# A change to a kernel

A Trainium2 kernel in raw Bass. Each change is traced through the code before it is run; then its result is given, and at the end why.

## The inputs

From the reference program:

~~~python
D_MODEL = 1024
BATCH = 1
SEQ = 256
DEPTH = 4
DEC_BATCH = 8
DEC_SEQ = 1
PAST_LEN = 1024
PAGE_SIZE = 128
N_MIXERS = 3
PLE_DIM = 256
D_FF = 4 * D_MODEL
NORM_EPS = 1e-6
CONV_W = 4
SSD_EXPAND = 2
SSD_D_INNER = SSD_EXPAND * D_MODEL
SSD_HEAD_DIM = 64
SSD_HEADS = SSD_D_INNER // SSD_HEAD_DIM
SSD_GROUPS = 8
SSD_STATE = 128
SSD_CONV_DIM = SSD_D_INNER + 2 * SSD_GROUPS * SSD_STATE
SSD_IN_DIM = SSD_D_INNER + SSD_CONV_DIM + SSD_HEADS
SSD_CHUNK = 128
MOBA_HEADS = 8
MOBA_HEAD_DIM = D_MODEL // MOBA_HEADS
MOBA_BLOCK = 256
MOBA_TOPK = 3
MOBA_QBLOCK = 8
LRU_WIDTH = D_MODEL
LRU_BLOCKS = 8
LRU_BLOCK_W = LRU_WIDTH // LRU_BLOCKS
LRU_C = 8.0
N_SSD_LAYERS = (DEPTH + 2) // 3
N_MOBA_LAYERS = (DEPTH + 1) // 3
N_LRU_LAYERS = DEPTH // 3
N_PAGES = PAST_LEN // PAGE_SIZE
N_POOL_PAGES = (DEC_BATCH * N_PAGES * 5) // 4
kernel_name = 'ssd_moba_rglru_hybrid_step'
~~~

The reference program's inputs, by name, type and shape:

~~~text
x_prompt: float32 [1, 256, 1024]
x_sample: float32 [8, 1, 1024]
state_ssd_conv: float32 [2, 8, 3, 4096]
state_ssd: float32 [2, 8, 32, 64, 128]
cache_k: float32 [1, 80, 128, 8, 128]
cache_v: float32 [1, 80, 128, 8, 128]
page_table: int32 [8, 8]
state_lru_conv: float32 [1, 8, 3, 1024]
state_lru: float32 [1, 8, 1024]
p_prompt: float32 [4, 1, 256, 256]
p_sample: float32 [4, 8, 1, 256]
norm_mix: float32 [4, 1024]
norm_mlp: float32 [4, 1024]
norm_ple: float32 [4, 1024]
norm_final: float32 [1024]
ssd_w_in: float32 [2, 1024, 6176]
ssd_conv_w: float32 [2, 4, 4096]
ssd_conv_b: float32 [2, 4096]
ssd_dt_bias: float32 [2, 32]
ssd_a_log: float32 [2, 32]
ssd_d: float32 [2, 32]
ssd_norm: float32 [2, 2048]
ssd_w_out: float32 [2, 2048, 1024]
moba_w_qkv: float32 [1, 1024, 3072]
moba_w_o: float32 [1, 1024, 1024]
lru_w_in: float32 [1, 1024, 2048]
lru_conv_w: float32 [1, 4, 1024]
lru_conv_b: float32 [1, 1024]
lru_w_a: float32 [1, 8, 128, 128]
lru_b_a: float32 [1, 8, 128]
lru_w_x: float32 [1, 8, 128, 128]
lru_b_x: float32 [1, 8, 128]
lru_lambda: float32 [1, 1024]
lru_w_out: float32 [1, 1024, 1024]
mlp_w_up: float32 [4, 1024, 4096]
mlp_w_down: float32 [4, 4096, 1024]
ple_w_proj: float32 [4, 256, 1024]
ple_w_gate: float32 [4, 1024, 1024]
~~~

## The kernel

This version passes the check below. Parts that the changes do not touch are left out, as marked.

~~~python
from contextlib import ExitStack
import concourse.bass as bass
from concourse import mybir
F32 = mybir.dt.float32
F32R = mybir.dt.float32r
I32 = mybir.dt.int32
BF16 = mybir.dt.bfloat16
ALU = mybir.AluOpType
ACT = mybir.ActivationFunctionType
AX = mybir.AxisListType.X
ds = bass.ds
P = 128
D = 1024
KT = D // P
SEQ = 256
NB = 8
T = SEQ + NB
# ... lines 18 to 25 left out
HEADS = 32
GROUPS = 8
# ... lines 28 to 53 left out
def build_trunk(nc, t_in, t_out):
# ... lines 55 to 57 left out
    with ctx:
        def sb(name, shape, dt=F32):
            return ctx.enter_context(nc.sbuf_tensor(name, shape, dt))
        def sem(name):
            return ctx.enter_context(nc.semaphore(name))
# ... lines 63 to 70 left out
        eo2 = sums[0:HEADS, 2, 0:2]
        grow = sums[0:GROUPS].rearrange("p a t -> p (a t)")[:, 0:GROUPS * P]
        ident = sb("ident", [P, P])
        ones = sb("ones", [P, P])
        zeros = sb("zeros", [P, 64])
# ... lines 76 to 80 left out
        colA = sb("colA", [P, 104])
# ... lines 82 to 84 left out
        hsm = sb("hsm", [HEADS, 6])
        evenodd = sb("evenodd", [HEADS, P])
        pairsel = sb("pairsel", [HEADS, XT])
# ... lines 88 to 95 left out
        ctx.enter_context(nc.sbuf_tensor("arena", [P, arena_bytes // 4 - 8], F32))
# ... lines 97 to 117 left out
        xg = at("xg", [P, KT, T], x0)
        xH = at("xH", [P, KT, T], x0 + KT * TILE_B, F32R)
        xL = at("xL", [P, KT, T], x0 + 2 * KT * TILE_B, F32R)
        A0, _ = row(0, [("xrow", [P, 2, D]), ("xrow8", [NB, D]), ("rowA", [104, P]), ("rowB", [96, P]),
                        ("rowC", [P, P]), ("rowD", [P, P]), ("rowE", [64, P])])
        Z, _ = row(0, [("zs", [P, XT, T]), ("xbc", [P, CT, T])])
# ... lines 124 to 137 left out
        S, _ = row(o1, [("spre", [P, CT, NB]), ("acum", [HEADS, SEQ])])
        xth, _ = row(o2, [("xth0", [P, 4, T]), ("xth1", [P, 4, T])])
        spl, o4 = row(o1 + 16384, [(f"sp{k}", [HEADS, T]) for k in range(6)])
        dte_, _ = row(o4, [("dte", [HEADS, SEQ]), ("vals", [HEADS, 17]), ("bvec", [HEADS, 2])])
        hv_, o5 = row(o1 + 33024, [("wdt", [P, KT, HEADS]), ("R", [HEADS, XT, 17]), ("dt", [HEADS, T]), ("dA", [HEADS, T])])
# ... lines 143 to 149 stand in the diff
        ysp, _ = row(XT * TILE_B, [("yH", [P, XT, T], F32R), ("yL", [P, XT, T], F32R)])
        M, m1 = row(0, [("qkv", [P, 3 * MH, T]), ("att", [P, KT, T]), ("rowS", [NB, 3, D])])
        pg, m2 = row(m1, [(f"pg{j}", [P, MH, P]) for j in range(PAGES)])
# ... lines 153 to 186 left out
        G = [ctx.enter_context(nc.psum_tensor(f"G{p}", [P, 2, 512], F32)) for p in range(2)]
        A = [ctx.enter_context(nc.psum_tensor(f"A{p}", [P, 2, 512], F32)) for p in range(2)]
        bank = [A[0][:, 0, :], A[0][:, 1, :], A[1][:, 0, :], A[1][:, 1, :],
                G[0][:, 0, :], G[0][:, 1, :], G[1][:, 0, :], G[1][:, 1, :]]
# ... lines 191 to 195 left out
        s_xg, s_xh, s_xl = sem("s_xg"), sem("s_xh"), sem("s_xl")
        s_ssq, s_var, s_std = sem("s_ssq"), sem("s_var"), sem("s_std")
        s_stored = sem("s_stored")
        s_const, s_load, s_load2, s_tp0 = sem("s_const"), sem("s_load"), sem("s_load2"), sem("s_tp0")
# ... lines 200 to 213 left out
        s_rT, s_bd, s_acH, s_crT, s_crH, s_cr = sem("s_rT"), sem("s_bd"), sem("s_acH"), sem("s_crT"), sem("s_crH"), sem("s_cr")
# ... lines 215 to 226 left out
        s_x, s_h = [sem(f"s_x{c}") for c in range(2)], sem("s_h")
# ... lines 228 to 309 left out
        def _(sp):
# ... lines 311 to 329 left out
                sp.dma_start(raw[r % 4][:], src.rearrange("(k p) n -> p k n", p=P)).then_inc(s_raw[r % 4], 16)
            outs = [0]
            def store(dst, src):
                outs[0] += 1
# ... lines 334 to 342 stand in the diff
                    loads(stage[i, "xbc"])
                    loads(stage[i, "z"])
                    out = stage[i, "ssd_out"]
                    load_one(out, 0)
# ... lines 347 to 421 left out
        def _(pe):
            mm = nc.tensor.matmul
            def tr(out, in_, k):
                return nc.tensor.transpose(out, in_, ident[0:k, 0:k])
            def norm_sum(n):
                pe.wait_ge(s_ssq, n + 1)
                mm(bank[0][:, 0:T], ones[:], ssq[:, 0, :], start=True, stop=False)
                mm(bank[0][:, 0:T], ones[:], ssq[:, 1, :], start=False, stop=True).then_inc(s_var, 1)
            def project(st, act_h, act_l, norm=None, ready=None, after=None, pairs=None, peel=False):
                kq_n = st["kq"]
                U = unroll_of(st)
                def body(it):
                    for u in range(U):
# ... lines 435 to 445 left out
                        for m, k in order:
# ... lines 447 to 454 left out
                            o = G[p][:, m, 0:T]
                            mm(o, whi[u % 2][:, k, w], act_h[:, x, :], start=first, stop=False)
                            mm(o, wlo[u % 2][:, k, w], act_h[:, x, :], start=False, stop=False)
                            done = mm(o, whi[u % 2][:, k, w], act_l[:, x, :], start=False, stop=last)
                        done.then_inc(s_mm, 1)
                        if norm is not None and is_first(it) and u == 0:
                            norm_sum(norm)
                        if after:
                            after(it, u)
                sweep(nc.tensor, st, body, peel=peel or norm is not None or pairs is not None)
# ... lines 465 to 483 stand in the diff
                tr(bank[2][:, 0:128], A0["rowC"][:], P)
                tr(bank[2][:, 128:256], A0["rowD"][:], P)
                tr(bank[2][:, 256:320], A0["rowE"][:], 64).then_inc(s_tp0, 1)
            def ssd(i, q):
                def conv_state(it, u):
                    if q == 0 and is_first(it) and u == 0:
                        factor_rows()
                    if is_first(it) and u == 1:
                        pe.wait_ge(s_ev, 1)
                        pe.wait_ge(s_wdt, 16 * (q + 1))
                        for k in range(KT):
                            t_ = mm(bank[1][0:HEADS, 0:T], hv_["wdt"][:, k, :], xg[:, k, :], start=(k == 0), stop=(k == KT - 1))
# ... lines 496 to 499 left out
                    for k in range(CT):
                        t_ = tr(bank[2 + k // 16][:, (k % 16) * 24:(k % 16 + 1) * 24],
# ... lines 502 to 505 left out
                def columns(it, u):
# ... lines 507 to 509 left out
                    for c in range(2):
                        tr(bank[2][:, c * HEADS:(c + 1) * HEADS], hv_["dt"][:, c * P:(c + 1) * P], HEADS)
                        tr(bank[2][:, (2 + c) * HEADS:(3 + c) * HEADS], S["acum"][:, c * P:(c + 1) * P], HEADS)
                        tr(bank[2][:, (4 + c) * HEADS:(5 + c) * HEADS], dte_["dte"][:, c * P:(c + 1) * P], HEADS)
                    mm(bank[3][:, 0:XT * 17], evenodd[:], hv_["R"][:].rearrange("h i v -> h (i v)"), start=True, stop=True)
                    for k in range(2):
                        t_ = mm(bank[1][HEADS * k:HEADS * (k + 1), 0:SEQ], ident[0:HEADS, 0:HEADS], S["acum"][:], start=True, stop=True)
                    t_.then_inc(s_dt6, 1)
                project(stage[i, "z"], xH, xL, after=columns, peel=True)
# ... lines 519 to 525 stand in the diff
                        for r in range(2):
                            mm(bank[4 + p][:, r * SEQ:(r + 1) * SEQ], sel(2 * p + r), hv2["acHL"][:],
                               start=(r == 0), stop=False, skip_group_check=True)
                        mm(bank[4 + p].rearrange("p (r t) -> p r t", r=2)[:, :, 0:P], identB[:], past[:].unsqueeze(1).to_broadcast([P, 2, P]),
# ... lines 530 to 532 left out
                    for r in range(4):
                        mm(bank[6][:, r * P:(r + 1) * P], sel(r), hv2["acHL"][:, P:SEQ], start=(r == 0), stop=False, skip_group_check=True)
                    mm(bank[6].rearrange("p (r t) -> p r t", r=4), identB[:], past[:].unsqueeze(1).to_broadcast([P, 4, P]),
                       start=False, stop=True, skip_group_check=True).then_inc(s_ar, 1)
                def columns_of(g):
# ... lines 538 to 541 left out
                    for c in range(2):
                        for t in range(2):
                            tr(bank[0][:, (2 * c + t) * P:(2 * c + t + 1) * P], xbc[:, 2 * g + t, c * P:(c + 1) * P], P)
                        t_ = tr(bank[1][:, c * P:(c + 1) * P], xbc[:, XT + g, c * P:(c + 1) * P], P)
                    t_.then_inc(s_tp, 1)
                def products(g):
                    if g:
                        pe.wait_ge(s_M, GROUPS * q + g)
                    mm(bank[2][:, 0:SEQ], xbc[:, XT + g, 0:P], xbc[:, 24 + g, 0:SEQ], start=True, stop=True)
                    mm(bank[2][:, SEQ:3 * P], xbc[:, XT + g, P:SEQ], xbc[:, 24 + g, P:SEQ], start=True, stop=True).then_inc(s_cb, 1)
                def back(g):
# ... lines 553 to 557 left out
                    for r in range(4):
                        half, c0 = slice(64 * (r % 2), 64 * (r % 2) + 64), (r // 2) * SEQ
                        mm(bank[3][half, c0:c0 + SEQ], xd[:, 0, r, :], w[:, r, 0:SEQ], start=True, stop=False)
                        t_ = mm(bank[3][half, c0 + P:c0 + SEQ], xd[:, 1, r, :], w[:, r, SEQ:3 * P], start=False, stop=True)
# ... lines 562 to 566 left out
                    for t in range(2):
                        for c in range(2):
                            t_ = mm(bank[7][:, t * P:(t + 1) * P], xde[:, c, 2 * t:2 * t + 2, :].rearrange("s r p -> s (r p)"),
# ... lines 570 to 578 left out
                tr(bank[3][:, 0:P], smp["xq"][:, 0, :], P)
                tr(bank[3][:, P:SEQ], smp["xq"][:, 1, :], P).then_inc(s_rT, 1)
                columns_of(1)
                exponents(1)
                for g in range(GROUPS):
                    if g + 1 < GROUPS:
                        products(g + 1)
                    else:
                        pe.wait_ge(s_exp, 3 * GROUPS * (q + 1))
                        for k in range(GROUPS):
                            t_ = tr(bank[4 + k // 4][0:NB, (k % 4) * P:(k % 4 + 1) * P], xbc[:, 24 + k, S_], P)
# ... lines 590 to 594 left out
                def outer(k, e):
# ... lines 596 to 598 left out
                    for c in range(2):
                        o, blk = bank[4 + 2 * e + c], slice(8 * e + 4 * c, 8 * e + 4 * c + 4)
                        bh, bl = (t[:, blk, :].rearrange("p i n -> p (i n)") for t in (bdH, bdL))
                        mm(o, smp["xmH"][:, k, :], bh, start=True, stop=False)
                        mm(o, smp["xmL"][:, k, :], bh, start=False, stop=False)
                        t_ = mm(o, smp["xmH"][:, k, :], bl, start=False, stop=True)
                    t_.then_inc(s_bb, 1)
                def spread(k):
                    if k:
                        pe.wait_ge(s_con, NB * q + k)
                    sel = hv2["id2"][0:NB, k:k + 1].to_broadcast([NB, P])
                    for a in range(2):
                        mm(bank[a], sel, smp["crH"][:, a * 512:(a + 1) * 512], start=True, stop=False)
                        t_ = mm(bank[a], sel, smp["crL"][:, a * 512:(a + 1) * 512], start=False, stop=True)
                    t_.then_inc(s_cc, 1)
                def norm_part(g):
                    pe.wait_ge(s_gq, GROUPS * q + g + 1)
                    for t in range(2):
                        t_ = mm(bank[2][0:GROUPS, 0:SEQ], gsel[:, g, :], xbc[:, 2 * g + t, 0:SEQ],
# ... lines 618 to 636 left out
                for g in range(GROUPS):
                    t_ = mm(bank[4 + g // 2][:, (g % 2) * SEQ:(g % 2 + 1) * SEQ], ident[0:GROUPS, g:g + 1].to_broadcast([GROUPS, P]),
                            hv2["grs"][:], start=True, stop=True)
# ... lines 640 to 642 left out
                ysv = hv2["ys"][:].rearrange("p (g e) b -> p g e b", e=2)
                for e in range(2):
                    t_ = mm(bank[3][:, 0:GROUPS * NB], ones[:], ysv[:, :, e, :], start=(e == 0), stop=(e == 1))
# ... lines 646 to 656 left out
            def moba():
# ... lines 658 to 697 left out
                def shares_T(f):
# ... lines 699 to 702 left out
                    mm(o[:, 256:288], ones[0:32, :], ms["dg"][:], start=True, stop=True).then_inc(s_sT, 1)
                def front(hh):
# ... lines 705 to 711 left out
                    mm(score_bank[:, P:3 * P], qkv[:, hh, P:SEQ], qkv[:, 8 + hh, 0:SEQ], start=True, stop=True).then_inc(s_mtp, 1)
# ... lines 713 to 797 left out
            def lru():
# ... lines 799 to 807 left out
                def gates(n):
# ... lines 809 to 814 left out
                    mm(A[n % 2][:, 1, 0:T], L["wax"][:, 8 + n, :], L["xc"][:, n, :], start=True, stop=True).then_inc(s_lg, 1)
# ... lines 816 to 823 left out
                def rows(it, u):
# ... lines 825 to 827 left out
                    for k in range(KT):
                        tr(A[0][0:LAST, k // 4, (k % 4) * P:(k % 4 + 1) * P], L["XR"][:, k, 256:256 + LAST], P)
                    for k in range(KT):
                        t_ = tr(A[1][0:9, k // 4, (k % 4) * P:(k % 4 + 1) * P], L["hs"][:, k, 255:T], P)
                    t_.then_inc(s_loT, 1)
                project(stage[2, "lru_out"], lo_["oH"], lo2["oL"], after=rows, pairs=mix_count(1))
            def mlp_ple(i):
# ... lines 835 to 837 left out
                for k in range(2):
                    for c in range(2):
                        tr(A[0][:, k, c * P:(c + 1) * P], ml["prow"][:, c, k * P:(k + 1) * P], P)
                    t_ = tr(A[0][:, k, SEQ:T], ml["prow8"][:, k * P:(k + 1) * P], NB)
# ... lines 842 to 847 left out
                def proj(u):
# ... lines 849 to 852 left out
                    for m in range(2):
                        for k in range(2):
                            t_ = mm(A[(u + 1) % 2][:, m, 0:T], ml["wp"][:, k, (2 * u + m) * P:(2 * u + m + 1) * P],
# ... lines 856 to 872 left out
            def final_T(r, o, c):
                pe.wait_ge(s_fin, r + 1)
                for k in (2 * r, 2 * r + 1):
                    half = slice((k % 4) * P, (k % 4 + 1) * P)
                    if c < 2:
                        t_ = tr(o[:, k // 4, half], fin["yfin"][:, k, c * P:(c + 1) * P], P)
                    else:
                        t_ = tr(o[0:NB, k // 4, half], fin["yfin"][:, k, SEQ:T], P)
# ... lines 881 to 883 left out
            for r in range(3):
                final_T(r, G[last_bank - 1], 0)
                final_T(r, A[1], 2)
            pe.wait_ge(s_ev, stage[DEPTH - 1, "gate"]["c0"] + 4)
            for r in range(3):
                final_T(r, G[last_bank], 1)
# ... lines 890 to 892 left out
            for c, (t0, m) in enumerate(((0, P), (P, P), (SEQ, NB))):
                for a in range(4):
                    t_ = mm(bank[0][0:m, c:c + 1], sums[:, a, t0:t0 + m], ones[:, 0:1], start=(a == 0), stop=(a == 3))
            t_.then_inc(s_var, 1)
            final_T(3, G[last_bank - 1], 0)
            final_T(3, A[1], 2)
            final_T(3, G[last_bank], 1).then_inc(s_tp0, 1)
        @block.scalar
        def _(act):
            fn = nc.scalar.activation
            def split(st, it, u):
# ... lines 904 to 910 left out
                fn(whi[u % 2][:], raw[(u + 2) % 4][:], ACT.Copy).then_inc(s_hi, 1)
# ... lines 912 to 926 left out
            def high(n, r):
                if n == 3 * DEPTH:
                    return
                act.wait_ge(s_xg, r + (4 * n + 1))
                fn(split_input(n)[0][:, ds(r * 2, 2), :], xg[:, ds(r * 2, 2), :], ACT.Copy).then_inc(s_xh, 1)
            def splits_out(st, n, after=None):
# ... lines 933 to 940 left out
                            high(n, r)
                        if after:
                            after(it, u)
                sweep(nc.scalar, st, body, peel=after is not None)
            def stored(i):
                act.wait_ge(s_stored, i + 1)
            at_row = 0
            for name in ("norm_mix", "norm_mlp", "norm_ple"):
                act.dma_start(A0["rowA"][at_row:at_row + 32, :], t_in[name].rearrange("i (k p) -> (i k) p", p=P)).then_inc(s_load, 16)
                at_row += 32
            act.dma_start(A0["rowA"][96:104, :], t_in["norm_final"].rearrange("(k p) -> k p", p=P)).then_inc(s_load, 16)
            def square_of(m, u):
                act.wait_ge(s_xg, 4 * (3 * m) + u + 1)
# ... lines 954 to 956 left out
            act.wait_ge(s_const, 1)
            fn(rstd[:, 0:1], epsc[:, 0:1], ACT.Sqrt)
            act.wait_ge(s_raw[0], 16)
# ... lines 960 to 972 stand in the diff
                xbc, zs, seq = Z["xbc"], Z["zs"], slice(0, SEQ)
                c0 = stage[i, "xbc"]["c0"]
                def tap(r, u):
# ... lines 976 to 981 left out
                    fn(S["rawlast"][:, ds(r * 2, 2), :], S[f"T{u % 2}"][:, :, SEQ:SEQ + LAST], ACT.Copy).then_inc(s_last, 1)
                    if isinstance(r, int) and r == 3:
                        act.wait_ge(s_cT, q + 1)
                        for a in range(2):
                            f = fn(cstT["stT"][:, 16 * a:16 * a + 16, :], bank[2 + a][:, 0:384].rearrange("p (t s) -> p t s", s=24), ACT.Copy)
# ... lines 987 to 993 left out
                act.wait_ge(s_dtV, 2 * q + 2)
                fn(dte_["vals"][:, 8:16], hv_["dA"][:, SEQ:T], ACT.Exp)
                fn(dte_["dte"][:], S["acum"][:], ACT.Exp, scale=-1.0, bias=S["acum"][:, SEQ - 1:SEQ]).then_inc(s_dtA, 1)
# ... lines 997 to 1002 stand in the diff
                def silus(r, u):
                    b = u % 2
                    act.wait_ge(s_ev, r + (z0 + 1))
# ... lines 1006 to 1011 left out
                for r in range(8):
                    if 0 < r < 7:
                        split(z, r // 4, r % 4)
# ... lines 1015 to 1021 stand in the diff
                    if g >= 2:
                        act.wait_ge(s_st, GROUPS * q + g - 1)
                    fn(grp[f"btm{g % 2}"][:], bank[1][:, 0:SEQ].rearrange("s (c n) -> s c n", c=2), ACT.Copy).then_inc(s_btm, 1)
                def decays(g):
# ... lines 1026 to 1028 left out
                    for p in range(2):
                        act.wait_ge(s_ar, 3 * n + p + 1)
                        for r in range(2):
                            h = 4 * g + 2 * p + r
                            f = fn(seg[:, 2 * p + r, 0:SEQ], bank[4 + p][:, r * SEQ:(r + 1) * SEQ], ACT.Exp, bias=hv2["tm"][:, 2, h:h + 1])
                        f.then_inc(s_exp, 1)
                    act.wait_ge(s_ar, 3 * n + 3)
                    for r in range(4):
                        h = 4 * g + r
                        f = fn(seg[:, r, SEQ:3 * P], bank[6][:, r * P:(r + 1) * P], ACT.Exp, bias=hv2["tm"][:, 3, h:h + 1])
                    f.then_inc(s_exp, 1)
                def state_out(g):
# ... lines 1041 to 1044 left out
                    fn(grp[f"stout{b}"][:], bank[7][:, 0:SEQ].rearrange("p (t n) -> p t n", t=2), ACT.Copy).then_inc(s_sev, 1)
# ... lines 1046 to 1053 left out
                fn(smp["crH"][:], G[0][0:NB].rearrange("b a n -> b (a n)"), ACT.Copy).then_inc(s_crH, 1)
                state_out(GROUPS - 1)
                def sample(k):
                    for t in range(XT):
                        f = fn(stx[k][:, t, :], stx[k][:, t, :], ACT.Copy, scale=hv2["hv"][:, t, 8 + k:9 + k])
# ... lines 1059 to 1061 left out
                for k in range(NB):
# ... lines 1063 to 1067 left out
                    if k == 5:
                        act.wait_ge(s_gv, 2 * q + 1)
                        fn(hv2["grs"][:], bank[2][0:GROUPS, 0:SEQ], ACT.Sqrt, scale=1.0 / 256, bias=epsc[0:GROUPS, 0:1]).then_inc(s_gr, 1)
                act.wait_ge(s_gv, 2 * q + 2)
                fn(hv2["grn"][:].rearrange("p g b -> p (g b)"), bank[3][:, 0:GROUPS * NB], ACT.Sqrt, scale=1.0 / 256,
                   bias=epsc[:, 0:1]).then_inc(s_gr, 1)
                for g in range(GROUPS):
                    act.wait_ge(s_yn, GROUPS * q + g + 1)
                    fn(ysp["yH"][:, 2 * g:2 * g + 2, :], zs[:, 2 * g:2 * g + 2, :], ACT.Copy).then_inc(s_yh, 1)
                def conv_rows(it, u):
                    if is_first(it) and u in (1, 2):
                        for k in range(4):
                            act.wait_ge(s_orT, 8 * q + 4 * (u - 1) + k + 1)
                            half = slice((4 * u + k - 4) * 512, (4 * u + k - 3) * 512)
                            fn(orow["orow"][:, half], bank[k][0:LAST, :], ACT.Copy).then_inc(s_orE, 1)
                splits_out(stage[i, "ssd_out"], 3 * i + 1, after=conv_rows)
            def moba():
                def query_rows(j, src):
                    act.wait_ge(s_rowT, j + 1)
                    fn(M["rowS"][:, j, :], src[0:NB].rearrange("b a n -> b (a n)"), ACT.Copy).then_inc(s_row, 1)
                def key_sums(t):
                    n, j = t // PAGES, t % PAGES
                    act.wait_ge(s_km, t + 1)
                    for hh in range(4):
                        f = fn(pg[f"pg{j}"][:, hh, :], pg[f"pg{j}"][:, hh, :], ACT.Copy, accum_out=ms[f"sq{n % 2}"][:, j, hh:hh + 1])
# ... lines 1093 to 1099 left out
                query_rows(1, G[0])
                query_rows(2, G[1])
                def exponentials(f):
                    act.wait_ge(s_sR, f + 1)
                    o = (G[0], A[1])[f]
# ... lines 1105 to 1114 left out
                def turned(hh):
# ... lines 1116 to 1118 left out
                    fn(mh[f"pt{hh % 2}"][:], pt_bank[:, 0:3 * P], ACT.Copy).then_inc(s_mpt, 1)
                def summed(n):
                    act.wait_ge(s_vd, 4 * PAGES * (n + 1))
                    fn(vO[n][:].rearrange("p h d -> p (h d)"), A[n][:].rearrange("p a n -> p (a n)"), ACT.Copy).then_inc(s_vo, 1)
# ... lines 1123 to 1146 left out
                fn(ao["oH"][:, :, 0:SEQ], M["att"][:, :, 0:SEQ], ACT.Copy).then_inc(s_mixh, 1)
                summed(1)
                act.wait_ge(s_att, 2)
                fn(ao["oH"][:, :, SEQ:T], M["att"][:, :, SEQ:T], ACT.Copy).then_inc(s_mixh, 1)
                splits_out(stage[1, "wo"], 4)
            def lru():
# ... lines 1153 to 1193 left out
                for n, s4 in enumerate(halves):
                    act.wait_ge(s_ly, n + 1)
                    fn(lo_["oH"][:, s4], xc[:, s4], ACT.Copy).then_inc(s_mixh, 1)
                split(st, 1, 3)
                def rows(it, u):
# ... lines 1199 to 1201 left out
                    fn(L["lrow"][:], A[0][0:LAST].rearrange("p a n -> p (a n)"), ACT.Copy).then_inc(s_loE, 1)
                    fn(L["hrow"][:], A[1][0:9].rearrange("p a n -> p (a n)"), ACT.Copy).then_inc(s_loE, 1)
                splits_out(stage[2, "lru_out"], 7, after=rows)
            def mlp_ple(i):
                stored(i)
                c0 = stage[i, "up"]["c0"]
                def square(r, u):
# ... lines 1209 to 1212 left out
                    fn(ml[f"rl{b}"][:], G[b][:, :, 0:T], ACT.Relu).then_inc(s_ev, 1)
# ... lines 1214 to 1245 left out
                    lru()
                mlp_ple(i)
            act.wait_ge(s_var, 3 * DEPTH + 1)
# ... lines 1249 to 1255 stand in the diff
        def _(pool):
            gp = nc.gpsimd
            gp.memset(ident[:], 0.0)
            gp.memset(ones[:], 1.0)
            gp.memset(zeros[:], 0.0)
# ... lines 1261 to 1268 left out
            gp.affine_select(out=ident[:], in_=ident[:], compare_op=ALU.not_equal, fill=1.0, base=0,
# ... lines 1270 to 1277 left out
            def squares(n):
                for r in range(4):
                    pool.wait_ge(s_xg, 4 * n + r + 1)
# ... lines 1281 to 1301 left out
            def ssd(i, q):
# ... lines 1303 to 1325 left out
                for k in range(3):
                    gp.tensor_tensor(cp[:, k], taps[:, :, :, k], colC[:, q, k * CT:(k + 1) * CT].unsqueeze(2).to_broadcast([P, CT, NB]), ALU.mult)
                pool.drain()
                gp.tensor_tensor(cp[:, 0], cp[:, 0], cp[:, 1], ALU.add)
                gp.tensor_tensor(cp[:, 2], cp[:, 2], colE[:, q * CT:(q + 1) * CT].unsqueeze(2).to_broadcast([P, CT, NB]), ALU.add)
# ... lines 1331 to 1333 left out
                def scaled(g):
# ... lines 1335 to 1338 left out
                    for c in range(2):
                        f = gp.tensor_tensor(grp[f"xde{b}"][:, c], grp[f"xd{b}"][:, c],
                                             hv2["tm"][:, 4 + c, 4 * g:4 * g + 4].unsqueeze(2).to_broadcast([P, 4, 64]), ALU.mult)
                    f.then_inc(s_xde, 1)
                def build(j):
                    if j < 2:
                        src, m, o = (hv2["rtH"], hv2["rtL"])[j], mask8[:], (smp["xmH"], smp["xmL"])[j][:]
                        side = 0
                    else:
                        half = slice(8 * (j % 2), 8 * (j % 2) + 8)
                        src, m, o = (hv2["rtH"], hv2["rtL"])[j // 2 - 1], mask16[:, half], (bdH, bdL)[j // 2 - 1][:, half, :]
                        side = 1
                    gp.tensor_tensor(o, src[:, side, :].bitcast(F32).unsqueeze(1).to_broadcast([P, 8, P]),
                                     m.unsqueeze(2).to_broadcast([P, 8, P]), ALU.mult).then_inc(s_bd, 1)
# ... lines 1353 to 1360 left out
            def moba():
                pool.wait_ge(s_ev, stage[1, "qkv"]["c0"])
                pool.dma_start(ptab[:], t_in["page_table"].rearrange("b j -> (b j)").unsqueeze(0)).then_inc(s_load2, 16)
# ... lines 1364 to 1432 left out
            pool.dma_start(A0["rowB"][0:32, :], t_in["lru_conv_w"][0].rearrange("k (j p) -> (k j) p", p=P)).then_inc(s_load2, 16)
            pool.dma_start(A0["rowB"][32:40, :], t_in["lru_conv_b"][0].rearrange("(k p) -> k p", p=P)).then_inc(s_load2, 16)
            pool.dma_start(A0["rowB"][40:48, :], t_in["lru_lambda"][0].rearrange("(k p) -> k p", p=P)).then_inc(s_load2, 16)
            pool.dma_start(A0["rowB"][48:56, :], t_in["lru_b_a"][0]).then_inc(s_load2, 16)
            pool.dma_start(A0["rowB"][56:64, :], t_in["lru_b_x"][0]).then_inc(s_load2, 16)
            pool.dma_start(A0["rowB"][64:96, :], t_in["ssd_norm"].rearrange("q (j p) -> (q j) p", p=P)).then_inc(s_load2, 16)
# ... lines 1439 to 1451 left out
        def _(dve):
# ... lines 1453 to 1495 left out
            def gained(n, r):
                if n == 3 * DEPTH:
                    dve.drain().then_inc(s_xg, 1)
                    for k in (2 * r, 2 * r + 1):
                        f = V.tensor_scalar(fin["yfin"][:, k, :], h[:, k, :], colA[:, 96 + k:97 + k], None, ALU.mult)
# ... lines 1501 to 1504 left out
                for t in range(2):
                    tile = r * 2 + t
                    f = V.tensor_scalar(xg[:, ds(tile, 1), :].rearrange("p o t -> p (o t)"), h[:, ds(tile, 1), :].rearrange("p o t -> p (o t)"),
                                        colA[:, ds(tile + col, 1)], None, ALU.mult)
                f.then_inc(s_xg, 1)
            def low(n, r):
# ... lines 1511 to 1514 left out
                V.tensor_tensor(lo[:, ds(r * 2, 2), :], xg[:, ds(r * 2, 2), :], hi_[:, ds(r * 2, 2), :].bitcast(F32), ALU.subtract).then_inc(s_xl, 1)
# ... lines 1516 to 1532 left out
            def bc(ap, n):
                return ap.unsqueeze(1).to_broadcast([ap.shape[0], n, ap.shape[1]])
# ... lines 1535 to 1554 left out
            V.tensor_copy(identB[:], ident[:])
            V.tensor_reduce(pairsel[:], ident[0:HEADS, 0:HEADS].rearrange("h (i e) -> h i e", e=2), AX, ALU.add)
            eo = ident[0:HEADS, 0:HEADS].rearrange("h (i e) -> h e i", e=2)
            V.tensor_reduce(eo2, eo, AX, ALU.add)
            dve.drain()
            V.tensor_copy(evenodd[:].rearrange("h (e p) -> h e p", e=2), eo2.unsqueeze(2).to_broadcast([HEADS, 2, 64]))
            dve.wait_ge(s_tp0, 1)
# ... lines 1562 to 1577 stand in the diff
                low(0, r)
            dve.wait_ge(s_hi, 2)
            V.tensor_tensor(wlo[1][:], raw[1][:], whi[1][:].bitcast(F32), ALU.subtract).then_inc(s_lo, 1)
            sq2, sq3 = Z["xbc"][:, 0:2, :], Z["xbc"][:, 2:4, :]
            dve.wait_ge(s_sq, 2)
            V.tensor_tensor(ssq, ssq, hh2, ALU.add)
            dve.wait_ge(s_sq, 4)
# ... lines 1585 to 1591 stand in the diff
            def add_h(r, p):
                hr = h[:, ds(r * 2, 2), :]
                V.tensor_tensor(hr, hr, G[p][:, :, 0:T], ALU.add).then_inc(s_ev, 1)
            def ssd(i, q):
# ... lines 1596 to 1598 left out
                def raw_out(r, p):
# ... lines 1600 to 1602 left out
                    V.tensor_tensor(S[f"T{p}"][:, :, 3:3 + T], G[p][:, :, 0:T], bc(rstd[:], 2), ALU.mult).then_inc(s_ev, 1)
# ... lines 1604 to 1615 left out
                def dt_head(it, u):
                    if is_first(it) and u == 1:
                        dve.wait_ge(s_dtp, q + 1)
                        V.tensor_tensor(sp[0], bank[1][0:HEADS, 0:T], rstd[0:HEADS, :], ALU.mult)
# ... lines 1620 to 1631 left out
                def z_out(r):
                    dve.wait_ge(s_mm, z["g0"] + r + 1)
                    V.tensor_tensor(zs[:, 2 * r:2 * r + 2, :], G[(r + z["c0"]) % 2][:, :, 0:T], bc(rstd[:], 2), ALU.mult).then_inc(s_ev, 1)
# ... lines 1635 to 1638 left out
                V.tensor_tensor(xbc[:, :, smpl], S["rawlast"][:, :, 3:LAST],
                                colC[:, q, 3 * CT:4 * CT].unsqueeze(2).to_broadcast([P, CT, NB]), ALU.mult)
# ... lines 1641 to 1646 left out
                V.tensor_tensor_scan(acum[:], ones[0:HEADS, 0:1].to_broadcast([HEADS, SEQ]), dA[:, seq], 0.0, ALU.mult, ALU.add).then_inc(s_dtV, 1)
                V.tensor_copy(vals[:, 0:8], dt[:, smpl])
                V.tensor_copy(vals[:, 16:17], hsm[:, 4 + q:5 + q])
                if q == 0:
                    V.tensor_reduce(mask8[:], ident[:].rearrange("p (b i) -> p b i", b=NB), AX, ALU.add)
                    V.tensor_reduce(mask16[:], ident[:].rearrange("p (b i) -> p i b", b=NB), AX, ALU.add)
                dve.wait_ge(s_dtA, 2 * q + 2)
                dve.drain()
                V.tensor_tensor(hv_["R"][:], vals[:].unsqueeze(1).to_broadcast([HEADS, XT, 17]),
                                pairsel[:].unsqueeze(2).to_broadcast([HEADS, XT, 17]), ALU.mult).then_inc(s_dt5, 1)
# ... lines 1657 to 1663 left out
                tm, hv, ys, xs = hv2["tm"], hv2["hv"], hv2["ys"], xbc[:, 0:XT, smpl]
                def columns():
                    dve.wait_ge(s_dt6, q + 1)
                    tmp = bank[2][:, 0:6 * HEADS].rearrange("p (j h) -> p j h", h=HEADS)
# ... lines 1668 to 1671 left out
                    dve.wait_ge(s_acH, q + 1)
                    lo = hv2["acHL"][HEADS:2 * HEADS, :]
                    V.tensor_tensor(lo, bank[1][HEADS:2 * HEADS, 0:SEQ], lo.bitcast(F32), ALU.subtract).then_inc(s_dt7, 1)
# ... lines 1675 to 1688 left out
                V.tensor_copy(xq[:, 1, :].rearrange("p (b g e) -> p b g e", b=NB, e=2),
                              xbc[:, XT:24, smpl].rearrange("p g b -> p b g").unsqueeze(3).to_broadcast([P, NB, GROUPS, 2]))
                dve.drain().then_inc(s_th, 1)
                def inputs(g):
# ... lines 1693 to 1697 left out
                    V.tensor_tensor(grp[f"xd{b}"][:], bank[0].rearrange("s (c r p) -> s c r p", c=2, p=64),
                                    tm[:, 0:2, 4 * g:4 * g + 4].unsqueeze(3).to_broadcast([P, 2, 4, 64]), ALU.mult).then_inc(s_xd, 1)
# ... lines 1700 to 1734 left out
                V.tensor_tensor(smp["crL"][:], G[0][0:NB].rearrange("b a n -> b (a n)"), smp["crH"][:].bitcast(F32), ALU.subtract).then_inc(s_cr, 1)
                gated(GROUPS - 1)
                def updated(k):
                    for e in range(2):
# ... lines 1739 to 1742 left out
                        V.tensor_tensor(half, half, G[e][:].rearrange("p a n -> p (a n)"), ALU.add).then_inc(s_add, 1)
# ... lines 1744 to 1753 left out
                for k in range(NB):
                    updated(k)
                    if k == NB - 1:
                        dve.wait_ge(s_gr, 2 * q + 1)
                        V.reciprocal(hv2["grs"][:], hv2["grs"][:]).then_inc(s_gs, 1)
# ... lines 1759 to 1785 left out
                V.tensor_tensor(zsg, zsg, hv2["grn"][:].unsqueeze(2).to_broadcast([P, GROUPS, 2, NB]), ALU.mult).then_inc(s_yn, 3)
# ... lines 1787 to 1793 left out
            def moba():
                qkv, att = M["qkv"], M["att"]
                def qkv_out(r, p):
                    V.tensor_tensor(qkv[:, ds(r * 2, 2), :], G[p][:, :, 0:T], bc(rstd[:], 2), ALU.mult).then_inc(s_ev, 1)
# ... lines 1798 to 1851 left out
                def normalised(f):
# ... lines 1853 to 1858 left out
                    V.tensor_scalar(ms["dg"][:], ident[0:32, 0:32], ms["gexp"][:, BLOCKS:BLOCKS + 1], gsc[:, 5:6], ALU.mult, ALU.mult).then_inc(s_sP, 1)
# ... lines 1860 to 1939 left out
            def lru():
# ... lines 1941 to 1953 left out
                def sample_conv():
# ... lines 1955 to 1964 left out
                    V.tensor_tensor(L["lspre"][:], L["lspre"][:], colB[:, 32:40].unsqueeze(2).to_broadcast([P, KT, NB]), ALU.add)
                    dve.drain()
                for u in range(4):
# ... lines 1968 to 1972 left out
                    V.tensor_tensor(Gt[:, 2 * u:2 * u + 2, :], G[(u + st["c0"]) % 2][:, :, 0:T], bc(rstd[:], 2), ALU.mult).then_inc(s_ev, 1)
# ... lines 1974 to 1985 left out
                for u in range(4):
                    dve.wait_ge(s_mm, st["g0"] + 4 + u + 1)
                    V.tensor_tensor(XR[:, 2 * u:2 * u + 2, 3:3 + T], G[(u + st["c0"]) % 2][:, :, 0:T], bc(rstd[:], 2), ALU.mult).then_inc(s_ev, 1)
# ... lines 1989 to 2038 left out
            def mlp_ple(i):
# ... lines 2040 to 2048 left out
                def down(r, p):
                    V.tensor_tensor(ml["t1"][:], G[p][:, :, 0:T], bc(rstd[:], 2), ALU.mult).then_inc(s_ev, 1)
# ... lines 2051 to 2056 left out
                for r in range(4):
# ... lines 2058 to 2061 left out
                    V.tensor_tensor(t1[:], G[(r + st["c0"]) % 2][:, :, 0:T], bc(rstd[:], 2), ALU.mult).then_inc(s_ev, 1)
# ... lines 2063 to 2081 left out
                else:
                    lru()
                mlp_ple(i)
            dve.wait_ge(s_std, 3 * DEPTH + 1)
# ... lines 2086 to 2092 stand in the diff
          "ssd_conv_w", "ssd_conv_b", "ssd_dt_bias", "ssd_a_log", "ssd_d", "ssd_norm", "ssd_w_out", "moba_w_qkv",
          "moba_w_o", "lru_w_in", "lru_conv_w", "lru_conv_b", "lru_w_a", "lru_b_a", "lru_w_x", "lru_b_x",
          "lru_lambda", "lru_w_out", "mlp_w_up", "mlp_w_down", "ple_w_proj", "ple_w_gate"]
OUTPUTS = [("y_p", (1, 256, 1024)), ("y_s", (8, 1, 1024)),
# ... lines 2097 to 2107 left out
    arrays, t_in, t_out = {}, {}, {}
# ... lines 2109 to 2111 left out
        t_in[name] = nc.dram_tensor(f"in_{name}", a.shape, mybir.dt.from_np(a.dtype), kind="ExternalInput").ap()
# ... lines 2113 to 2117 left out
~~~

## The check

Each version is built for the chip and then run in the instruction-level simulator with its race detector on. The run must end, and the outputs must be finite and agree with the reference within bounds. A version can fail by a data race, a semaphore race, a deadlock, NaN or inf, wrong values, a read of memory that it has not written, or a refusal by the build. The simulator fills memory that was never written with NaN and refuses most reads of bytes that still belong to an earlier tile.

## Change 1, to the kernel above

~~~diff
--- before.py
+++ after.py
@@ -143,7 +143,7 @@
         for b in range(2):
             S[f"T{b}"] = at(f"T{b}", [P, 2, 268], o5 + 2144 * b)
         hv2, _ = row(x1, [("rawlast", [P, CT, LAST]), ("hv", [P, XT, 17]), ("tm", [P, 6, HEADS]), ("ys", [P, XT, NB]),
-                          ("acHL", [2 * HEADS, SEQ], F32R), ("id2", [2 * HEADS, HEADS], F32R), ("grs", [GROUPS, SEQ]),
+                          ("acHL", [P, SEQ], F32R), ("id2", [P, HEADS], F32R), ("grs", [GROUPS, SEQ]),
                           ("rtH", [P, 2, P], F32R), ("rtL", [P, 2, P], F32R), ("grn", [P, GROUPS, NB])])
         S["rawlast"] = hv2["rawlast"]
         orow, _ = row(0, [("orow", [LAST, CONVD])])
@@ -334,9 +334,9 @@
                 sp.dma_start(dst, src).then_inc(s_out, 16)
             def stored():
                 sp.wait_ge(s_out, 16 * outs[0])
-            sp.dma_start(A0["xrow8"][:], t_in["x_sample"].rearrange("b s d -> (b s) d")).then_inc(s_x[0], 16)
             for c in range(2):
                 sp.dma_start(A0["xrow"][:, c, :], t_in["x_prompt"][0][c * P:(c + 1) * P, :]).then_inc(s_x[c], 16)
+            sp.dma_start(A0["xrow8"][:], t_in["x_sample"].rearrange("b s d -> (b s) d")).then_inc(s_x[1], 16)
             for i in range(DEPTH):
                 q = i // 3
                 if i in SSD_LAYERS:
@@ -465,19 +465,18 @@
             pe.wait_ge(s_const, 1)
             pe.wait_ge(s_load, 16 * 4)
             tr(bank[3][:, 0:104], A0["rowA"][:], 104).then_inc(s_tp0, 1)
-            pe.wait_ge(s_x[0], 16 * 2)
-            for k in range(KT):
-                t_ = tr(G[0][:, k // 4, (k % 4) * P:(k % 4 + 1) * P], A0["xrow"][:, 0, k * P:(k + 1) * P], P)
-            t_.then_inc(s_tp0, 1)
+            for c in range(2):
+                pe.wait_ge(s_x[c], 16)
+                for k in range(KT):
+                    t_ = tr(G[c][:, k // 4, (k % 4) * P:(k % 4 + 1) * P], A0["xrow"][:, c, k * P:(k + 1) * P], P)
+                    if k % 4 == 3:
+                        t_.then_inc(s_tp0, 1)
+            pe.wait_ge(s_x[1], 16 * 2)
             for k in range(KT):
                 t_ = tr(bank[0][:, k * NB:(k + 1) * NB], A0["xrow8"][:, k * P:(k + 1) * P], NB)
             t_.then_inc(s_tp0, 1)
-            pe.wait_ge(s_x[1], 16)
-            for k in range(KT):
-                t_ = tr(G[1][:, k // 4, (k % 4) * P:(k % 4 + 1) * P], A0["xrow"][:, 1, k * P:(k + 1) * P], P)
-            t_.then_inc(s_tp0, 1)
-            for k in range(4):
-                mm(bank[1], ident[:], A0["xrow"][:, k // 2, (k % 2) * 512:(k % 2 + 1) * 512], start=True, stop=True)
+            for k in range(3):
+                mm(bank[1], ident[:], A0["xrow"][:, 0, 0:512], start=True, stop=True)
             def factor_rows():
                 pe.wait_ge(s_load2, 16 * 12)
                 tr(bank[1][:, 128:224], A0["rowB"][:], 96)
@@ -519,7 +518,7 @@
                 def exponents(g):
                     n = GROUPS * q + g
                     def sel(r):
-                        return hv2["id2"][:, 4 * g + r:4 * g + r + 1].to_broadcast([2 * HEADS, P])
+                        return hv2["id2"][:, 4 * g + r:4 * g + r + 1].to_broadcast([P, P])
                     for p in range(2):
                         if n:
                             pe.wait_ge(s_exp, 3 * n - 2 + p)
@@ -960,13 +959,13 @@
             fn(whi[0][:], raw[0][:], ACT.Copy).then_inc(s_hi, 1)
             act.wait_ge(s_h, 1)
             fn(h[:, :, 0:P], G[0][:].rearrange("p a (k t) -> p (a k) t", t=P), ACT.Copy)
-            fn(h[:, :, SEQ:T], bank[0][:, 0:KT * NB].rearrange("p (k b) -> p k b", b=NB), ACT.Copy)
             for r in range(4):
                 high(0, r)
-            fn(h[:, :, P:SEQ], G[1][:].rearrange("p a (k t) -> p (a k) t", t=P), ACT.Copy).then_inc(s_h, 1)
+            fn(h[:, :, P:SEQ], G[1][:].rearrange("p a (k t) -> p (a k) t", t=P), ACT.Copy)
+            fn(h[:, :, SEQ:T], bank[0][:, 0:KT * NB].rearrange("p (k b) -> p k b", b=NB), ACT.Copy).then_inc(s_h, 1)
             act.wait_ge(s_raw[1], 16)
             fn(whi[1][:], raw[1][:], ACT.Copy).then_inc(s_hi, 1)
-            act.wait_ge(s_h, 2)
+            act.wait_ge(s_h, 3)
             for u, o in enumerate((ssq, hh2, Z["xbc"][:, 0:2, :], Z["xbc"][:, 2:4, :])):
                 fn(o, h[:, 2 * u:2 * u + 2, :], ACT.Square).then_inc(s_sq, 1)
             def ssd(i, q):
@@ -997,6 +996,9 @@
                 for k in range(2):
                     p = slice(HEADS * k, HEADS * (k + 1))
                     fn(hv2["id2"][p, :], ident[p, p], ACT.Copy)
+                fn(hv2["id2"][2 * HEADS:P, :], zeros[2 * HEADS:P, 0:HEADS], ACT.Copy)
+                fn(hv2["acHL"][2 * HEADS:P, :].rearrange("p (a b) -> p a b", b=64),
+                   zeros[2 * HEADS:P, :].unsqueeze(1).to_broadcast([P - 2 * HEADS, SEQ // 64, 64]), ACT.Copy)
                 act.wait_ge(s_conv, 17 * (q + 1))
                 act.wait_ge(s_last, 16 * (q + 1))
                 z0 = stage[i, "z"]["c0"]
@@ -1015,7 +1017,7 @@
                     silus(r, r)
                     if r == 3:
                         act.wait_ge(s_dt6, q + 1)
-                        fn(hv2["acHL"][:], bank[1][0:2 * HEADS, 0:SEQ], ACT.Copy).then_inc(s_acH, 1)
+                        fn(hv2["acHL"][0:2 * HEADS, :], bank[1][0:2 * HEADS, 0:SEQ], ACT.Copy).then_inc(s_acH, 1)
                 act.wait_ge(s_dt7, q + 1)
                 def column_copy(g):
                     act.wait_ge(s_tp, GROUPS * q + g + 1)
@@ -1249,7 +1251,7 @@
             fn(rstd[:, 0:2], bank[0][:, 0:2], ACT.Sqrt, scale=1.0 / D, bias=epsc[:, 0:1])
             fn(rstd[0:NB, 2:3], bank[0][0:NB, 2:3], ACT.Sqrt, scale=1.0 / D, bias=epsc[0:NB, 0:1]).then_inc(s_std, 1)
             act.wait_ge(s_fin, 5)
-            act.wait_ge(s_tp0, 6)
+            act.wait_ge(s_tp0, 8)
             fn(fin["yrow"][:, 0, :], G[last_bank - 1][:].rearrange("p a b -> p (a b)"), ACT.Copy, scale=rstd[:, 0:1])
             fn(fin["yrow8"][:], A[1][0:NB].rearrange("p a b -> p (a b)"), ACT.Copy, scale=rstd[0:NB, 2:3]).then_inc(s_finE, 1)
         @block.gpsimd
@@ -1562,16 +1564,14 @@
             V.tensor_copy(colA[:], bank[3][:, 0:104])
             dve.drain()
             for c in range(2):
-                dve.wait_ge(s_tp0, c + 3)
-                if c == 0:
-                    V.tensor_tensor(xg[:, :, SEQ:T], bank[0][:, 0:KT * NB].rearrange("p (k b) -> p k b", b=NB),
-                                    colA[:, 0:KT].unsqueeze(2).to_broadcast([P, KT, NB]), ALU.mult)
                 for k in range(KT):
+                    if k % 4 == 0:
+                        dve.wait_ge(s_tp0, 2 + 2 * c + k // 4)
                     f = V.tensor_scalar(xg[:, k, c * P:(c + 1) * P], G[c][:, k // 4, (k % 4) * P:(k % 4 + 1) * P], colA[:, k:k + 1], None, ALU.mult)
-                    if c and k % 2:
-                        f.then_inc(s_xg, 1)
-                if c == 0:
-                    f.then_inc(s_h, 1)
+                f.then_inc(s_h, 1)
+            dve.wait_ge(s_tp0, 6)
+            V.tensor_tensor(xg[:, :, SEQ:T], bank[0][:, 0:KT * NB].rearrange("p (k b) -> p k b", b=NB),
+                            colA[:, 0:KT].unsqueeze(2).to_broadcast([P, KT, NB]), ALU.mult).then_inc(s_xg, 4)
             dve.wait_ge(s_hi, 1)
             V.tensor_tensor(wlo[0][:], raw[0][:], whi[0][:].bitcast(F32), ALU.subtract).then_inc(s_lo, 1)
             for r in range(4):
@@ -1585,7 +1585,7 @@
             V.tensor_tensor(sq2, sq2, sq3, ALU.add)
             dve.drain()
             V.tensor_tensor(ssq, ssq, sq2, ALU.add).then_inc(s_ssq, 1)
-            dve.wait_ge(s_tp0, 5)
+            dve.wait_ge(s_tp0, 7)
             V.tensor_copy(colB[:], bank[1][:, 128:224])
             V.tensor_scalar(colC[:], bank[2][:, 0:256].rearrange("p (q c) -> p q c", q=2), 0.5, None, ALU.mult)
             V.tensor_scalar(colE[:], bank[2][:, 256:320], 0.5, None, ALU.mult)
@@ -2086,7 +2086,7 @@
             V.reciprocal(rstd[:, 0:2], rstd[:, 0:2])
             V.reciprocal(rstd[0:NB, 2:3], rstd[0:NB, 2:3])
             dve.drain().then_inc(s_fin, 1)
-            dve.wait_ge(s_tp0, 6)
+            dve.wait_ge(s_tp0, 8)
             V.tensor_scalar(fin["yrow"][:, 1, :], G[last_bank][:].rearrange("p a b -> p (a b)"), rstd[:, 1:2], None, ALU.mult).then_inc(s_finE, 1)
 INPUTS = ["x_prompt", "x_sample", "state_ssd_conv", "state_ssd", "cache_k", "cache_v", "page_table", "state_lru_conv",
           "state_lru", "p_prompt", "p_sample", "norm_mix", "norm_mlp", "norm_ple", "norm_final", "ssd_w_in",
~~~

### Trace

1. Hunks in order.
   - `acHL` and `id2` grow from 64 to 128 partitions, with the same columns.
   - The `xrow8` load moves behind both `xrow` loads and from `s_x[0]` to `s_x[1]`.
   - PE prologue: a loop over c with `s_tp0` raised per half of G[c], then the `xrow8` transposes into bank[0], then 3 dummy matmuls into bank[1] in place of 4.
   - `sel` broadcasts to [P, P].
   - ACT: the `h[:, :, SEQ:T]` copy moves after the G[1] copy, and the wait on `s_h` becomes 3.
   - ACT: zero fills of `id2` and `acHL` rows 64 to 127; the copy from bank[1] is now sliced to `[0:2 * HEADS, :]`.
   - `s_tp0` thresholds go 6 to 8 (ACT, DVE) and 5 to 7 (DVE).
   - DVE prologue: waits per half, one `s_h` increment per c, and a single `s_xg` += 4 at the end.

2. Shapes and space. Per partition `acHL` is 256 x 4 = 1024 bytes and `id2` 32 x 4 = 128 bytes, before and after. Nothing after them in the `row` list moves if placement goes by bytes per partition. Neighbours in that list, such as `rtH` and `tm`, already span P partitions. The helper `row` is left out. No space question arises.

3. `s_tp0` by hand. rowA gives 1. For c = 0, k = 3 gives 2 and k = 7 gives 3. For c = 1 they give 4 and 5. `xrow8` gives 6, `factor_rows` 7, and the last `final_T` 8. DVE waits `2 + 2 * c + k // 4` at k % 4 == 0: 2, 3, 4, 5, then 6, then 7 before colB, then 8. ACT's final wait is 8. All increments come from PE, whose matmuls complete in program order, so each threshold names one event.

4. PSUM collisions in the prologue. After `s_tp0` = 2 DVE reads G[0][:, 0] (bank[4]) while PE writes G[0][:, 1] (bank[5]) and later G[1]; the banks differ. At 6 DVE reads bank[0] while PE writes bank[1]. ACT reads G[0] after `act.wait_ge(s_h, 1)`, which the last c = 0 read by DVE raises. Could ACT read G[1] or bank[0] beside DVE? Before those copies stands `high(0, r)`, which waits `s_xg` at r + 1, that is 1 to 4. The only increment is now the `+4` on DVE's bank[0] operation, behind its G[1] reads. Both ACT reads follow it.

5. `s_h` and `s_xg`. `s_h` goes 1 and 2 from DVE, and 3 from ACT's bank[0] copy. `act.wait_ge(s_h, 1)` is issued before ACT's own increment, so only DVE can meet it; the wait for 3 needs all of them. `s_xg` ends at 4 as before, and waits for 1 to 4 are met together, after all of `xg` is written. The increment by 4 is on a compute instruction; the code also has `.then_inc(s_yn, 3)`. No cycle shows: ACT issues `whi[0]` before waiting, DVE waits on PE only, and PE waits on loads only.

6. Overwriting of G and bank[0]. `norm_sum` writes bank[0] after `s_ssq`, which follows DVE's waits on `s_sq`, which follow ACT's squares, after `s_h` = 3. So ACT's bank[0] copy is complete. The G[1] copy precedes ACT's `whi[1]`, whose `s_hi` = 2 gates `wlo[1]`. The waits at the head of `project` are left out.

7. Zero fills. `zeros` is [P, 64], set by `gp.memset(zeros[:], 0.0)`, and ACT waited `s_const`. `zeros[64:128, 0:32]` is [64, 32], matching `id2[64:128, :]`. `acHL[64:128, :]` viewed as (a b) with b = 64 is [64, 4, 64], matching the broadcast of [64, 64] to [64, 4, 64]. Start partition is 64 on both sides. The contraction then adds 64 rows of 0 x 0, so the sums do not change. No NaN can enter, since both operands are filled.

8. Order of the fills against PE. They precede on ACT the copy `fn(hv2["acHL"][0:2 * HEADS, :], ...)` that raises `s_acH`; DVE waits `s_acH` and raises `s_dt7`. ACT completes in order, so whatever orders `exponents` after the copy and the low part also covers the fills; PE's own wait is in left-out lines. What sat earlier in rows 64 to 127 of those bytes is not shown, though `id2` rows 0 to 63 are written at the same point in the stream.

9. Dummy matmuls read `A0["xrow"][:, 0, 0:512]`, covered by the `s_x[0]` wait, with [128, 512] output in one bank. `factor_rows` later overwrites bank[1] on the same engine.

10. Loads. SP issues `xrow[:, 0, :]` with `s_x[0]` += 16, then `xrow[:, 1, :]` with `s_x[1]` += 16, then `xrow8` with `s_x[1]` += 16, back to back with no wait between. PE runs `pe.wait_ge(s_x[c], 16)`. For c = 0 there is one DMA on `s_x[0]`, so 16 means it landed. For c = 1 two DMAs are in flight on `s_x[1]`, whose final value is 32. Does 16 mean that `xrow[:, 1, :]` landed?

11. The Trainium skill, in its DMA page, says completion is not FIFO per issuing engine, and that with two DMAs in flight on one semaphore a wait for the first one's 16 can pass on increments of the second. `xrow8` has 8 rows in its slowest dimension, so k is at most 8, and the issuing sequencer writes the other 8 or more at once. `xrow8` moves 32 KiB against 512 KiB. So 8 early counts plus 8 from `xrow8`'s engines reach 16 while `xrow[:, 1, :]` is still landing.

12. Consequence. PE then transposes `A0["xrow"][:, 1, ...]` into G[1] with nothing ordering it after its load. The later `pe.wait_ge(s_x[1], 16 * 2)` comes only before the `xrow8` transposes, after the reads in question. Before the change, `s_x[0]` carried two DMAs but was waited on only at 32, the total, and `s_x[1]` carried one; each wait then stood for all its increments. Other printed DMA waits, `s_load` at 16 * 4 and `s_load2` at 16 * 12, appear to wait for totals too.

13. Weighing. The counts, banks, fills and shapes hold on the printed lines. The wait for 16 on `s_x[1]` can be met by increments of either of two unordered DMAs, which is a semaphore race at the very start of the program and is there on every schedule for a detector that judges order rather than timing. The unordered read of `xrow[:, 1, :]` is its consequence. The remaining doubt is whether the detector takes two DMAs of one SP queue as ordered; nothing on the page supports that. The forecast is a semaphore race at `pe.wait_ge(s_x[c], 16)` with c = 1.

Verdict before the run: it fails with a semaphore race (chance of passing: 14 in 100).

### Result

The version failed with a semaphore race.

~~~text
SemaphoreRace: PE (I-1314) waits for semaphore $196 s_x1 >= 16, which can be met by SP (I-215) (incremented it to 16) and also by SP (I-216) (incremented it to 32): on hardware the wait may pass after either.
~~~

## Trying a fix

Steps 10 to 12 found this fault. Likely I-215 is the load of `xrow[:, 1, :]` and I-216 that of `xrow8`; I-1314 is PE's wait for 16 on `s_x1`. Waiting there for the total, 32, removes the ambiguity without another semaphore.

~~~diff
--- before.py
+++ after.py
@@ -467,5 +467,5 @@
             tr(bank[3][:, 0:104], A0["rowA"][:], 104).then_inc(s_tp0, 1)
             for c in range(2):
-                pe.wait_ge(s_x[c], 16)
+                pe.wait_ge(s_x[c], 16 * (c + 1))
                 for k in range(KT):
                     t_ = tr(G[c][:, k // 4, (k % 4) * P:(k % 4 + 1) * P], A0["xrow"][:, c, k * P:(k + 1) * P], P)
~~~

For c = 0 the wait stays at 16, the one load's total; for c = 1 it becomes 32, which only both loads together reach. The later wait for 32 is then already met. No count changes and no cycle arises, since SP issues both loads without waiting on PE. The remaining risk is a fault hidden behind this one, such as the zero fills of rows 64 to 127 meeting an earlier reader in left-out lines. That risk is modest. Chance of passing: 84 in 100.

The patched version passed the check.

The run confirms that asking for 32 on `s_x[1]` ends the race; the patched version was not run on a chip. The patch cures the fault but adds more order than needed: the transposes of `xrow[:, 1, :]` now also wait for `xrow8`, which gives up their overlap with that load. The later `pe.wait_ge(s_x[1], 16 * 2)` is redundant. That SP's loads and the fills raise no trouble rested partly on left-out lines.

## Why change 1 failed

The rule for DMAs that share a semaphore is that an increment which a wait does not count must be ordered after that wait, or after the increments that it does count. With the two `s_x[1]` loads in flight together, neither held for a wait at 16, so that wait could not stand for `xrow[:, 1, :]` alone. The message applies it, and the Trainium skill's DMA page gives its ground: loads from one issuing engine do not complete in order, and one in flight can fill another's count. Before the change, each wait on an `s_x` stood for every load on it. By that page a chip running the failing version could transpose stale `xrow` bytes into G[1] (not run).

The trace in hindsight. The forecast before the first run was right. Steps 10 to 12 decided it, and they hold: two loads on `s_x[1]`, a wait at half their total, and the covering wait after the reads.

The last sentence of step 5 is too broad: ACT waits on `s_const` and `s_raw[0]` before it issues `whi[0]`, PE also waits on `s_const`, and DVE later waits on ACT's `s_hi` and `s_sq`.

Step 12's "appear to wait for totals" agrees with the printed loads for `s_load` (3 + 1), but for `s_load2` it rested on left-out lines: six loads into rowB are printed, and the `ptab` load raises `s_load2` too. Steps 2, 6 and 8 also left points to lines not printed. The result settles step 13's doubt for this wait: the checker does not take the increments of these two loads of one SP queue on `s_x[1]` as ordered. The patched version keeps the fills, the per-half `s_tp0` counts and the `s_xg` step of 4, so those pass in the simulator together.

To carry over. When a change moves a DMA onto a semaphore that another DMA in flight already raises, recount every wait on it. Each DMA that a wait does not count must be ordered after that wait or after the completions that it counts; otherwise the wait must count that DMA too, or the DMA needs its own semaphore. Issue order on one queue does not order completion.
